# A change to a kernel

A Trainium2 kernel in Tile for eight cores. Each change is traced through the code before it is run; then its result is given, and at the end why.

## The inputs

From the reference program:

~~~python
D_MODEL = 1024
BATCH = 1
SEQ = 512
DEPTH = 2
F32 = jnp.float32
CTX_LEN = 256
GRID_W = 64
BRANCH_WIDTH = D_MODEL // 2
N_BRANCH = 3
POOL_GROUPS = 4
POOL_WINDOWS = (2, 4, 8, 16)
POOL_WIDTH = BRANCH_WIDTH
POOL_GDIM = POOL_WIDTH // POOL_GROUPS
M_HEADS = 4
M_HDIM = BRANCH_WIDTH // M_HEADS
M_WIDTH = M_HEADS * M_HDIM
M_CHUNK = 128
A_HDIM = 64
A_Q_HEADS = BRANCH_WIDTH // A_HDIM
A_KV_HEADS = A_Q_HEADS // 4
A_GROUP = A_Q_HEADS // A_KV_HEADS
A_Q_WIDTH = A_Q_HEADS * A_HDIM
A_KV_WIDTH = A_KV_HEADS * A_HDIM
WINDOW = 128
A_BLOCK = 128
ROPE_BASE = 10000.0
ROPE_PAIRS = A_HDIM // 4
D_FF = ((8 * D_MODEL + 3 * 256 - 1) // (3 * 256)) * 256
SPLIT_SIZES = (POOL_WIDTH, M_WIDTH, M_WIDTH, M_WIDTH, M_WIDTH, 2 * M_HEADS, 2 * M_HEADS,
               A_Q_WIDTH, A_KV_WIDTH, A_KV_WIDTH, N_BRANCH * D_MODEL)
IN_WIDTH = sum(SPLIT_SIZES)
DN_ALPHA = (2 * DEPTH) ** 0.25
DN_BETA = (8 * DEPTH) ** -0.25
LN_EPS = 1e-5
_drawn_inputs = setup_float32
def setup_float32(seed: int = 0) -> dict:
    key = jax.random.key(0)
    ks = jax.random.split(key, 24)
    L = DEPTH
    def nrm(k, shape, s):
        return jax.random.normal(k, shape, F32) * s
    return {
        'x': nrm(ks[0], (BATCH, SEQ, D_MODEL), 1.0),
        'c': nrm(ks[1], (BATCH, D_MODEL), 1.0),
        'ctx': nrm(ks[2], (BATCH, CTX_LEN, D_MODEL), 1.0),
        'c_ctx': nrm(ks[3], (D_MODEL,), 1.0),
        'w_mod': nrm(ks[4], (L, D_MODEL, 6 * D_MODEL), 0.5 * D_MODEL ** -0.5),
        'b_mod': nrm(ks[5], (L, 6 * D_MODEL), 0.01),
        'w_in': nrm(ks[6], (L, D_MODEL, IN_WIDTH), D_MODEL ** -0.5),
        'pool_w': nrm(ks[7], (L, POOL_GROUPS, POOL_GDIM, POOL_GDIM), POOL_GDIM ** -0.5),
        'pool_scale': 1.0 + nrm(ks[8], (L, POOL_WIDTH), 0.02),
        'm_b_i': nrm(ks[9], (L, 2, M_HEADS), 0.1),
        'm_b_f': jnp.linspace(3.0, 6.0, M_HEADS, dtype=F32) + nrm(ks[10], (L, 2, M_HEADS), 0.1),
        'm_norm_w': 1.0 + nrm(ks[11], (L, M_WIDTH), 0.02),
        'attn_sink': nrm(ks[12], (L, A_KV_HEADS, A_GROUP), 0.5),
        'w_branch': nrm(ks[13], (L, N_BRANCH, BRANCH_WIDTH, D_MODEL), BRANCH_WIDTH ** -0.5),
        'w_out': nrm(ks[14], (L, D_MODEL, D_MODEL), DN_BETA * D_MODEL ** -0.5),
        'ln1_g': 1.0 + nrm(ks[15], (L, D_MODEL), 0.02),
        'ln1_b': nrm(ks[16], (L, D_MODEL), 0.02),
        'ln2_g': 1.0 + nrm(ks[17], (L, D_MODEL), 0.02),
        'ln2_b': nrm(ks[18], (L, D_MODEL), 0.02),
        'w_ffn_gate': nrm(ks[19], (L, D_MODEL, D_FF), D_MODEL ** -0.5),
        'w_ffn_up': nrm(ks[20], (L, D_MODEL, D_FF), D_MODEL ** -0.5),
        'w_ffn_down': nrm(ks[21], (L, D_FF, D_MODEL), DN_BETA * D_FF ** -0.5),
    }
def setup_float32(seed=0):
    import zlib
    import numpy as np
    out = dict(_drawn_inputs(seed))
    spreads = {}
    factors = {'ctx': 3.78,
     'c_ctx': 3.193,
     'b_mod': 8.0,
     'pool_scale': 37.85,
     'm_b_i': 25.349,
     'm_norm_w': 60.675,
     'attn_sink': 64.0}
    for name, (base, spread) in spreads.items():
        noise = np.random.default_rng([zlib.crc32(name.encode()), seed]).standard_normal(out[name].shape)
        drawn = base * np.exp(spread * noise) if base else spread * noise
        out[name] = __import__('jax').numpy.asarray(drawn.astype(out[name].dtype))
    for name, factor in factors.items():
        out[name] = (out[name] * factor).astype(out[name].dtype)
    return out
def setup_inputs():
    return {k: jnp.asarray(v).astype(jnp.bfloat16) for k, v in setup_float32(0).items()}
~~~

## The kernel

This version passes the check below. Parts that the changes do not touch are left out, as marked.

~~~python
import numpy as np
import ml_dtypes
import concourse.bass as bass
from concourse import mybir
CORES = ("core_a", "core_b", "hbm")
F32 = mybir.dt.float32
BF = mybir.dt.bfloat16
A = mybir.AluOpType
AF = mybir.ActivationFunctionType
ALPHA = 4.0 ** 0.25
EPS = 1e-5
GROUP = [list(range(8))]
NEG = -1.0e30
# ... lines 14 to 24 left out
    return np.ascontiguousarray(np.asarray(a, dtype=np.float32).astype(ml_dtypes.bfloat16))
def _tables():
# ... lines 27 to 50 left out
    t["av"] = np.concatenate([avx, avc], axis=1).astype(np.float32)
    t["cf"] = np.concatenate([ident, ident[:, ::-1], triF, triB, np.ones((128, 128)), id38, pm], axis=1).astype(np.float32)
    inv = 10000.0 ** (-np.arange(16, dtype=np.float64) / 16)
    row = np.repeat(np.arange(8), 64)
    col = np.tile(np.arange(64), 8)
    cos = np.zeros((64, 512)); sin = np.zeros((64, 512))
    for d in range(64):
        ax, half, f = d // 32, (d % 32) // 16, d % 16
        ang = (row if ax == 0 else col) * inv[f]
        cos[d] = np.cos(ang)
        sin[d] = np.sin(ang) * (-1.0 if half == 0 else 1.0)
    t["rope"] = _bf(np.concatenate([np.tile(cos, (2, 1)), np.tile(sin, (2, 1))], axis=1))
    bands = np.zeros((8, 128, 5 * 128))
    for r in range(8):
        w = (2, 4, 8, 16)[r // 2]
        T = 384
        P = np.zeros((T, T))
        for tt in range(T):
            lo, hi = max(tt - w // 2, 0), min(tt - w // 2 + w, T)
            P[lo:hi, tt] = 1.0 / (hi - lo)
        P -= np.eye(T)
        bands[r, :, 0:128] = P[0:128, 0:128]
        bands[r, :, 128:256] = P[128:256, 128:256]
        bands[r, :, 256:384] = P[256:384, 256:384]
# ... lines 75 to 81 stand in the diff
    for par in range(2):
        qx = 256 * par + np.arange(256)
        qc = 128 * par + np.arange(128)
        o = 0
        for d in range(2):
            for b in range(6):
# ... lines 88 to 99 stand in the diff
                    j = 2 * par + s
                    seq = 2 + j if d == 0 else 5 - j
                else:
                    seq = par if d == 0 else 1 - par
                selb[par, 32 * d + seq, (d * 3 + s) * 128:(d * 3 + s + 1) * 128] = 1.0
                oneh[par, :, (d * 3 + s) * 12 + 6 * d + seq] = 1.0
    t["mk"] = _bf(mk)
    t["selb"] = selb.astype(np.float32)
    t["oneh"] = oneh.astype(np.float32)
    return t
def kernel(tc, ins, outs):
    nc = tc.nc
    V, S, PE, G, SP = nc.vector, nc.scalar, nc.tensor, nc.gpsimd, nc.sync
    tb = {k: nc.inline_tensor(v, name="tb_" + k) for k, v in _tables().items()}
    pid = SP.partition_id()
    ppid = PE.partition_id()
    ppar = PE.snap(ppid % 2)
    vpid = V.partition_id()
    with (
        tc.sbuf_pool(name="const", bufs=1) as cp,
        tc.sbuf_pool(name="wts", bufs=1) as wp,
        tc.sbuf_pool(name="act", bufs=1) as ap_,
        tc.sbuf_pool(name="sm", bufs=2) as sp_,
        tc.psum_pool(name="psA", bufs=4) as psA,
        tc.psum_pool(name="psB", bufs=2) as psB,
    ):
        def ps(shape=(128, 512), dt=F32):
            return psA.tile(list(shape), dt, name="ps", tag="ps")
# ... lines 128 to 137 left out
        SP.dma_start(out=c2[:, :, 0], in_=ins["c"][0].rearrange("(p j) -> p j", p=128))
        SP.dma_start(out=c2[:, :, 1], in_=ins["c_ctx"].rearrange("(p j) -> p j", p=128))
# ... lines 140 to 156 left out
        def hold(t):
            if HOLD[0] is not None:
                v = t[0:1]
                while len(v.shape) > 2:
                    v = v[:, 0]
                V.tensor_copy(v[:, 0:1], HOLD[0])
        xin = {}
        def load_x(s, nm, eng):
            d = STR[s]
            t = ap_.tile([128, d["F"]], BF, name=f"xin{s}", tag=f"xb{s}")
            for g in range(d["ng"]):
                eng.dma_start(out=t[g * d["tn"]:(g + 1) * d["tn"], :], in_=ins[nm][0][:, g * d["F"]:(g + 1) * d["F"]])
            xin[s] = t
        av = cp.tile([128, 256], F32, name="av")
        cbf = cp.tile([128, 576], BF, name="cbf")
        load_x("x", "x", S)
        S.dma_start(out=av[:], in_=tb["av"][:, :])
        wmA = load_mod(0, 0, 2, ["bigA"])
        fetch_mod(wmA)
        load_x("c", "ctx", G)
        S.dma_start(out=cbf[:], in_=tb["cbf"][:, :])
        IDB, SWAP, MPREV, MNEXT, SEL = (cbf[:, 0:128], cbf[:, 128:256], cbf[:, 256:384], cbf[:, 384:512], cbf[:, 512:576])
        cf = cp.tile([128, 5 * 128 + 76], F32, name="cf")
        IDF, JF, TRIF, TRIB, ONES = (cf[:, i * 128:(i + 1) * 128] for i in range(5))
        I38, PM = cf[0:38, 640:678], cf[0:38, 678:716]
        STR["x"]["AV"], STR["c"]["AV"] = av[:, 0:128], av[:, 128:256]
        def win_parts(l):
            w = {}
            wr = ins["w_in"][l].rearrange("(k p) c -> p k c", p=128)
            h, kv = pid // 2, pid // 4
            def part(nm, pieces):
                t = wp.tile([128, 8, sum(n for _, n in pieces)], BF, name=f"{nm}_{l}", tag=nm)
                o = 0
                hold(t)
                for off, n in pieces:
                    SP.dma_start(out=t[:, :, o:o + n], in_=wr[:, :, off if isinstance(off, slice) else bass.ds(off, n)])
                    o += n
                w[nm] = t
            def first():
                part("wA", [(pid * 64, 64), (kv * 64 + 3216, 64), (h * 128 + 1536, 128), (slice(2560, 2576), 16)])
                b16 = wp.tile([128, 16], BF, name=f"b16{l}")
# ... lines 198 to 211 stand in the diff
        T_ = {}
        def load_tables():
            for nm, shape, dt, src in (
                ("rope", [128, 1024], BF, tb["rope"][:, :]),
                ("bands", [128, 640], BF, tb["bands"][bass.ds(pid, 1), :, :].rearrange("o p f -> (o p) f")),
                ("selb", [38, 768], F32, tb["selb"][bass.ds(pid % 2, 1), :, :].rearrange("o p f -> (o p) f")),
                ("oneh", [128, 72], F32, tb["oneh"][bass.ds(pid % 2, 1), :, :].rearrange("o p f -> (o p) f")),
                ("mk", [128, 2 * 1792], BF, tb["mk"][bass.ds(pid % 2, 1), :, :].rearrange("o p f -> (o p) f")),
            ):
                T_[nm] = cp.tile(shape, dt, name=nm)
                hold(T_[nm])
                SP.dma_start(out=T_[nm][:], in_=src)
        def load_mid(l, w):
            wb = ins["w_branch"][l]
            def ld(nm, shape, src, rows=slice(0, 128)):
                t = wp.tile(shape, BF, name=f"{nm}_{l}", tag=nm)
                hold(t[rows])
                SP.dma_start(out=t[rows], in_=src)
                w[nm] = t
            ld("pw", [128, 4, 128], ins["pool_w"][l].rearrange("g c d -> c g d"))
            sc4 = wp.tile([128, 8], BF, name=f"sc4_{l}", tag="sc4")
            hold(sc4)
            SP.dma_start(out=sc4[:, 0:4], in_=ins["pool_scale"][l].rearrange("(g p) -> p g", p=128))
            SP.dma_start(out=sc4[:, 4:8], in_=ins["m_norm_w"][l].rearrange("(g p) -> p g", p=128))
            w["sc4"] = sc4
            ld("w0r", [128, 4, 128], wb[0].rearrange("(h p) c -> p h c", p=128))
            ld("w1", [128, 4, 128], wb[1].rearrange("(h p) c -> p h c", p=128))
            ld("w2", [128, 8, 128], wb[2].rearrange("(h p) c -> p h c", p=64), slice(64, 128))
            ld("wo", [128, 8, 128], ins["w_out"][l].rearrange("(h p) c -> p h c", p=128))
        def load_ln(l, w):
            for nm in ("ln1_g", "ln1_b", "ln2_g", "ln2_b"):
                for s in ("x", "c") if l == 0 else ("x",):
                    d = STR[s]
                    t = wp.tile([128, d["F"]], BF, name=f"{nm}{s}_{l}", tag=nm + s)
                    hold(t)
                    for g in range(d["ng"]):
                        SP.dma_start(out=t[g * d["tn"]:(g + 1) * d["tn"], :], in_=ins[nm][l:l + 1, g * d["F"]:(g + 1) * d["F"]].to_broadcast([d["tn"], d["F"]]))
                    w[nm + s] = t
        def prep_mid(l, w, after):
            sc4f = wp.tile([128, 8], F32, name=f"sc4f_{l}", tag="sc4f")
            V.tensor_copy(sc4f[0:1, 0:1], after)
            V.tensor_copy(sc4f[:], w["sc4"][:])
# ... lines 254 to 261 stand in the diff
            pwT = wp.tile([128, 512], BF, name=f"pwT_{l}", tag="pwT")
            S.copy(pwT[:], pT[:, 0:512])
            w0p = wp.tile([64, 8, 128], BF, name=f"w0p_{l}", tag="w0p")
            for hf in range(2):
                q = ps((64, 512))
                for r in range(4):
                    rr = hf * 4 + r
                    PE.matmul(q[:, r * 128:(r + 1) * 128], lhsT=pwT[:, rr * 64:(rr + 1) * 64], rhs=w0s[:, rr // 2, :], start=True, stop=True)
                S.copy(w0p[:, hf * 4:hf * 4 + 4, :], q[:].rearrange("p (r c) -> p r c", r=4))
            w["w0p"], w["w1s"] = w0p, w1s
        def load_ffn(l, w):
            g = wp.tile([128, 8, 352], BF, name=f"wg_{l}", tag="wg")
            u = wp.tile([128, 8, 352], BF, name=f"wu_{l}", tag="wu")
            d = wp.tile([128, 8, 3, 128], BF, name=f"wd_{l}", tag="wd")
            for t in (g, u, d):
                hold(t)
            SP.dma_start(out=g[:], in_=ins["w_ffn_gate"][l].rearrange("(k p) c -> p k c", p=128))
            SP.dma_start(out=u[:], in_=ins["w_ffn_up"][l].rearrange("(k p) c -> p k c", p=128))
            src = ins["w_ffn_down"][l].rearrange("(r f) c -> f r c", r=8)
            for b in range(3):
                n = 128 if b < 2 else 96
                SP.dma_start(out=d[0:n, :, b, :], in_=src[b * 128:b * 128 + n, :, :])
# ... lines 284 to 297 stand in the diff
        V.tensor_copy(dum[:, 14:15], dum[:, bass.ds(vpid, 1)])
        S.activation(dum[:, 13:14], dum[:, 12:13], AF.Tanh)
        c2t = sp_.tile([128, 16], F32, name="c2t")
        S.activation(c2t[:], c2[:].rearrange("p j t -> p (j t)"), AF.Tanh, scale=0.5)
        c2s = cp.tile([128, 8, 2], BF, name="c2s")
        c2u = sp_.tile([128, 16], F32, name="c2u")
        V.scalar_tensor_tensor(c2u[:], c2t[:], 1.0, c2[:].rearrange("p j t -> p (j t)"), A.add, A.mult)
        V.tensor_scalar(c2s[:].rearrange("p j t -> p (j t)"), c2u[:], 0.5, None, A.mult)
        def exchange(o, i, pat, kind="repeat"):
            with tc.collective(replica_groups=GROUP, shared_outs=[o], sems=1) as cc:
                (recv,) = cc.sems
                inc = cc.remote_dma_broadcast_einops(o, i, remote_sem=recv, **{kind: pat})
                cc.wait_inc(recv, inc, acquire=[o])
        def modulation(l, wb, nb, nm):
            ws, bmod = wb[0], wb[1]
            jn = 8 // len(ws)
            p = ps((128, 2 * nb))
# ... lines 315 to 321 stand in the diff
            exchange(ma[:], mine[:], "R p f -> S p R f")
            return ma[:].rearrange("p r (b t) -> p (r b) t", b=nb)
        def mod_scale(mv):
            V.tensor_scalar(mv, mv, 1.0, None, A.add)
            return mv
        def mod_gate(l, nm, view, base):
            g = cp.tile([128, 2], F32, name=f"{nm}_{l}")
            V.tensor_scalar(g[:], view[:, bass.ds(vpid + base, 1), :].rearrange("p o t -> p (o t)"), 0.5, None, A.mult)
            return g
        def pow_rstd(r):
            G.tensor_tensor(r, r, mhalf[0:r.shape[0], :], A.pow)
        def stats(src, d):
            bs = sp_.tile([128, 6], F32, name="lnbs")
            V.bn_stats(bs[:], src)
            mv = sp_.tile([128, 2], F32, name="lnmv")
            V.bn_aggr(mv[:], bs[:])
            V.scalar_tensor_tensor(mv[:, 1:2], mv[:, 0:1], mv[:, 0:1], mv[:, 1:2], A.mult, A.add)
            p = ps((128, 2))
            PE.matmul(p[:, 0:2], lhsT=d["AV"], rhs=mv[:], start=True, stop=True)
# ... lines 341 to 343 left out
            V.scalar_tensor_tensor(r[:], s2[:, 0:1], s2[:, 0:1], s2[:, 1:2], A.mult, A.subtract)
            V.tensor_scalar(r[:], r[:], -1.0, EPS, A.mult, A.add)
            pow_rstd(r[:])
            return s2[:, 0:1], r[:]
        def ln_norm(s, src):
            d = STR[s]
            mu, r = stats(src[:], d)
            xn = ap_.tile([128, d["F"]], BF, name="xn", tag=f"xb{s}")
# ... lines 352 to 377 left out
        def gather_h(mines, name):
# ... lines 379 to 387 left out
            with tc.collective(replica_groups=GROUP, shared_outs=outs_, sems=1) as cc:
                (recv,) = cc.sems
                inc = 0
                for o_, i_ in zip(outs_, ins_):
                    inc += cc.remote_dma_broadcast_einops(o_, i_, remote_sem=recv, repeat="R p k t -> S p k R t")
# ... lines 393 to 411 left out
        SP.dma_start(out=cf[:], in_=tb["cf"][:, :])
# ... lines 413 to 419 left out
        for l in range(2):
            last = l == 1
            w = W[l]
            streams = ("x",) if last else ("x", "c")
            NQ = 256 if last else 384
            nslot = 2 if last else 3
            def xr(k):
                return hT["x"][:, slot("x", k), :]
            def cr(k):
                return hT["c"][:, slot("c", k), :]
            def proj(wt, c0, rhs_fn, n):
                p = ps((128, 512))
                for k in range(8):
                    PE.matmul(p[:, 0:n], lhsT=wt[:, k, c0:c0 + 128], rhs=rhs_fn(k), start=k == 0, stop=k == 7)
                return p
            fill = []
            tg = ap_.tile([128, 3, 768], F32, name="tg", tag="tg")
            oT = ap_.tile([128, 384], F32, name="oT")
# ... lines 438 to 447 left out
            def q_proj(c0):
                p = ps((128, 512))
                for k in range(8):
                    PE.matmul(p[:, 0:256], lhsT=w["wQO"][:, k, c0:c0 + 128], rhs=qx(k), start=k == 0, stop=k == 7)
                if not last:
                    for k in range(8):
                        PE.matmul(p[:, 256:384], lhsT=w["wQO"][:, k, c0:c0 + 128], rhs=qc(k), start=k == 0, stop=k == 7)
                return p
            def o_fill():
                p = q_proj(128)
                S.activation(oT[:, 0:NQ], p[:, 0:NQ], AF.Tanh, scale=0.5)
            def filler():
                if fill:
                    fill.pop(0)()
            pvv = ap_.tile([128, 6, 257], BF, name="pvv")
            G.memset(pvv[:, :, 256:257], 1.0)
            gt = ap_.tile([128, 12, 8], F32, name="gt")
            b16v = w["b16"][:].rearrange("p (t d h) -> p d t h", t=2, d=2)
            for b in range(6):
                p = ps((128, 512))
                for k in range(8):
                    lt = hT["x"][:, slot("x", k), b * 128:(b + 1) * 128] if b < 4 else hT["c"][:, slot("c", k), (b - 4) * 128:(b - 3) * 128]
                    PE.matmul(p[:, 0:272], lhsT=lt, rhs=w["wA"][:, k, :], start=k == 0, stop=k == 7)
                S.copy(pvv[:, b, 0:256], p[:, 0:256])
                if b < 4:
                    f, bb = 2 + b, 11 - b
                else:
                    f, bb = b - 4, 7 - (b - 4)
                V.tensor_tensor(
                    gt[:, f:bb + 1:bb - f, :].rearrange("p d (t h) -> p d t h", t=2),
                    p[:, 256:272].rearrange("p (t d h) -> p d t h", t=2, d=2),
                    b16v, A.add)
# ... lines 480 to 510 stand in the diff
            PE.matmul(rp[:], lhsT=apad[:, 0, :], rhs=IDF, start=True, stop=False)
            PE.matmul(rp[:], lhsT=apad[:, 1, :], rhs=JF, start=False, stop=True)
            msc = sp_.tile([38, 128], F32, name="msc")
            V.tensor_tensor_scan(msc[:], rp[:], zz[:], 0.0, A.max, A.max)
            dg = sp_.tile([38, 38], F32, name="dg")
            V.tensor_scalar(dg[:], I38, msc[:, 127:128], None, A.mult)
            r12 = ap_.tile([128, 2, 512], F32, name="r12", tag="rr")
            r1, r2 = r12[:, 0, :], r12[:, 1, :]
# ... lines 519 to 527 stand in the diff
            V.tensor_tensor(pmx[:], pp[:], PM, A.mult)
            pre = sp_.tile([38, 1], F32, name="pre")
# ... lines 530 to 551 stand in the diff
            V.tensor_tensor(em[:, 0:6], mcp[:, 0:6], Bc[:, 0:6], A.subtract)
            V.tensor_tensor(em[:, 6:12], mcp[:, 32:38], Bc[:, 6:12], A.subtract)
            emo = sp_.tile([128, 6, 12], F32, name="emo")
            G.tensor_tensor(emo[:], em[:].unsqueeze(1).to_broadcast([128, 6, 12]), T_["oneh"][:].rearrange("p (a b) -> p a b", a=6), A.mult)
            em6s = sp_.tile([128, 6], F32, name="em6s")
# ... lines 557 to 565 stand in the diff
                def go():
                    p = ps((64, 512))
                    bands = T_["bands"]
                    for j in range(nb):
                        srcs = [(j, 0 if j == 0 else (2 if j == nb - 1 else 1))]
                        if j > 0:
                            srcs.append((j - 1, 3))
                        if j < nb - 1:
                            srcs.append((j + 1, 4))
                        for i, (sb, bi) in enumerate(srcs):
                            PE.matmul(p[:, j * 128:(j + 1) * 128], lhsT=pvv[:, tb0 + sb, 0:64], rhs=bands[:, bi * 128:(bi + 1) * 128], start=i == 0, stop=i == len(srcs) - 1)
                    S.copy(ubA[0:64, o:o + nb * 128], p[:, 0:nb * 128])
                return go
            fill.append(pool_fill(0, 4, 0))
            if not last:
                fill.append(pool_fill(512, 2, 4))
            fill.append(o_fill)
            for s in streams:
                for i in range(3):
                    fill.append(gate_fill(i, s))
            ablk = [(0, j, True) for j in range(4)] + ([] if last else [(512, j, False) for j in range(2)])
# ... lines 587 to 593 stand in the diff
                n = 256
                if isx:
                    for kb in (j - 1, j, j + 1):
                        if kb < 0 or kb > 3:
                            continue
                        PE.matmul(sp2[:, n:n + 128], lhsT=q, rhs=kk[:, kb * 128:(kb + 1) * 128], start=True, stop=kb == j)
                        if kb != j:
# ... lines 601 to 714 stand in the diff
                for f in WP1[1:]:
                    f()
                load_ln(0, w)
            else:
                mB = mod1[:, 16:48, :]
            g1 = mod_gate(l, "g1", mB, 0)
            g2 = mod_gate(l, "g2", mB, 24)
            sc2 = mod_scale(mB[:, 16:24, :])
            sh2 = mB[:, 8:16, :]
            Y = {}
# ... lines 725 to 738 stand in the diff
                    PE.matmul(p[:, 0:n], lhsT=w["w1s"][:, h, :], rhs=UM[:, 2 * h:2 * h + 2, mo:mo + n // 2], start=h == 0, stop=h == 3)
                pb.append(p)
                y01 = ap_.tile([128, 2, 512], F32, name="y01", tag="rr")
                y2 = ap_.tile([128, 512], F32, name="y2", tag="XD")
                y3 = sp_.tile([128, 512], F32, name="y3", tag="tm")
                for i, gi in enumerate((0, 2, 1)):
                    yo = y01[:, i, 0:n] if i < 2 else y2[:, 0:n]
                    V.scalar_tensor_tensor(yo, tg[:, gi, o:o + n], 1.0, pb[i][:, 0:n], A.add, A.mult)
                    if i == 1:
                        G.tensor_tensor(y3[:, 0:n], y01[:, 0, 0:n], y01[:, 1, 0:n], A.add)
                yb = ap_.tile([128, n], BF, name="yb", tag=f"xb{s}")
                V.tensor_tensor(yb[:], y3[:, 0:n], y2[:, 0:n], A.add)
                Yt = ap_.tile([128, 8, n], BF, name="Y", tag="bigB" if s == "x" else "UM")
                exchange(Yt[:], yb[:], "R p f -> S p R f")
                Y[s] = Yt
            def send(s, sb):
                d = STR[s]
                rc = ap_.tile([128, 8, d["tn"]], BF, name="rc", tag=f"rc{s}")
                exchange(rc[:], sb[:], "R p S t -> S p R t", "rearrange")
                return rc
            def col_out(s, steps, o, n, sb, gcol):
                p = ps()
                tn, gi = STR[s]["tn"], STR[s]["ti"]
                for i, (a, b) in enumerate(steps):
                    PE.matmul(p[:, 0:n], lhsT=a, rhs=b, start=i == 0, stop=i == len(steps) - 1)
                V.tensor_scalar(sb[:, o // tn:(o + n) // tn, :], p[:, 0:n].rearrange("p (s t) -> p s t", t=tn), gcol[:, gi:gi + 1], None, A.mult)
            def post_norm(s, rc, xprev, gn, bn, out_dt):
# ... lines 766 to 774 left out
                mu, rs = stats(r, d)
# ... lines 776 to 801 left out
                hid = ap_.tile([128, 3, n], BF, name=f"hid{ci}", tag=("qkr", "XD", "kT")[ci])
# ... lines 803 to 842 left out
~~~

## The check

Each version is built for the chip and then run in the instruction-level simulator with its race detector on. The run must end, and the outputs must be finite and agree with the reference within bounds. A version can fail by a data race, a semaphore race, a deadlock, NaN or inf, wrong values, a read of memory that it has not written, or a refusal by the build. The simulator fills memory that was never written with NaN and refuses most reads of bytes that still belong to an earlier tile. Tile gives a tile its slot at its first write; tiles of one tag take their slots in the order in which the code first writes them, while other ready work may be reordered; a deadlock over slots is found when the kernel is built.

## Change 1, to the kernel above

~~~diff
--- before.py
+++ after.py
@@ -75,7 +75,7 @@
         bands[r, :, 384:512] = P[0:128, 128:256]
         bands[r, :, 512:640] = P[256:384, 128:256]
     t["bands"] = _bf(bands)
-    mk = np.zeros((2, 128, 2 * (4 * 256 + 2 * 384)))
+    mk = np.full((2, 128, 2 * (4 * 256 + 2 * 384)), -NEG)
     selb = np.zeros((2, 38, 6 * 128))
     oneh = np.zeros((2, 128, 6 * 12))
     s6 = np.zeros((2, 38, 6))
@@ -88,12 +88,12 @@
                 if b < 4:
                     tt = 128 * b + i
                     ok = (tt[:, None] <= qx[None, :]) if d == 0 else (tt[:, None] >= qx[None, :])
-                    mk[par, :, o:o + 256] = np.where(ok, 0.0, NEG)
+                    mk[par, :, o:o + 256] = np.where(ok, -NEG, NEG)
                     o += 256
                 else:
                     tt = 128 * (b - 4) + i
                     ok = (tt[:, None] <= qc[None, :]) if d == 0 else (tt[:, None] >= qc[None, :])
-                    mk[par, :, o + 256:o + 384] = np.where(ok, 0.0, NEG)
+                    mk[par, :, o + 256:o + 384] = np.where(ok, -NEG, NEG)
                     o += 384
             for s in range(3):
                 if s < 2:
@@ -198,14 +198,13 @@
                 SP.dma_start(out=b16[:, 0:8], in_=ins["m_b_i"][l].flatten().unsqueeze(0).to_broadcast([128, 8]))
                 SP.dma_start(out=b16[:, 8:16], in_=ins["m_b_f"][l].flatten().unsqueeze(0).to_broadcast([128, 8]))
                 w["b16"] = b16
+                nsk = wp.tile([1, 1], BF, name=f"nsk{l}")
+                SP.dma_start(out=nsk[:], in_=ins["attn_sink"][l].flatten().unsqueeze(0)[:, bass.ds(pid, 1)])
+                w["sink"] = nsk
                 part("wQK", [(pid * 64 + 2576, 64), (kv * 64 + 3088, 64)])
             def second():
                 part("wK", [(h * 128 + 1024, 128)])
                 part("wQO", [(h * 128 + 512, 128), (h * 128 + 2048, 128)])
-                nsk = wp.tile([128, 1], BF, name=f"nsk{l}")
-                hold(nsk)
-                SP.dma_start(out=nsk[:], in_=ins["attn_sink"][l].flatten().unsqueeze(0)[:, bass.ds(pid, 1)].to_broadcast([128, 1]))
-                w["sink"] = nsk
             def third():
                 part("wG", [(pid * 128 + 3344 + i * 1024, 128) for i in range(3)])
             return w, first, second, third
@@ -254,8 +253,8 @@
             w1s = wp.tile([128, 4, 128], BF, name=f"w1s_{l}", tag="w1s")
             w0s = wp.tile([128, 4, 128], BF, name=f"w0s_{l}", tag="w0s")
             for g in range(4):
-                G.tensor_scalar(w1s[:, g, :], w["w1"][:, g, :], sc4f[:, 4 + g:5 + g], 0.5, A.mult, A.mult)
-                G.tensor_scalar(w0s[:, g, :], w["w0r"][:, g, :], sc4f[:, g:g + 1], None, A.mult)
+                V.tensor_scalar(w1s[:, g, :], w["w1"][:, g, :], sc4f[:, 4 + g:5 + g], 0.5, A.mult, A.mult)
+                V.tensor_scalar(w0s[:, g, :], w["w0r"][:, g, :], sc4f[:, g:g + 1], None, A.mult)
             pT = ps((128, 512), BF)
             for g in range(4):
                 PE.transpose(pT[:, g * 128:(g + 1) * 128], w["pw"][:, g, :], IDB)
@@ -284,14 +283,18 @@
             w["g"], w["u"], w["d"] = g, u, d
         apad = cp.tile([128, 2, 38], F32, name="apad")
         G.memset(apad[:], 0.0)
+        zz12 = cp.tile([128, 6], F32, name="zz12")
+        G.memset(zz12[:], 0.0)
         zz = cp.tile([38, 128], F32, name="zz")
         G.memset(zz[:], 0.0)
         negM = cp.tile([38, 128], F32, name="negM")
         G.memset(negM[:], 0.0)
         mhalf = cp.tile([128, 1], F32, name="mhalf")
         G.memset(mhalf[:], -0.5)
-        ones2 = cp.tile([1, 2], BF, name="ones2")
+        ones2 = cp.tile([1, 128], BF, name="ones2")
         G.memset(ones2[:], 1.0)
+        ebase = cp.tile([128, 12], F32, name="ebase")
+        G.memset(ebase[:], float(np.e))
         dum = cp.tile([1, 16], BF, name="dum")
         G.memset(dum[:], 0.0)
         V.tensor_copy(dum[:, 15:16], dum[:, bass.ds(vpid // 2, 1)])
@@ -315,7 +318,7 @@
             for b in range(nb):
                 for j in range(8):
                     PE.matmul(p[:, b * 2:b * 2 + 2], lhsT=ws[j // jn][:, j % jn, b * 128:(b + 1) * 128], rhs=c2s[:, j, :], start=j == 0, stop=False)
-                PE.matmul(p[:, b * 2:b * 2 + 2], lhsT=bmod[:, b * 128:(b + 1) * 128], rhs=ones2[:], start=False, stop=True)
+                PE.matmul(p[:, b * 2:b * 2 + 2], lhsT=bmod[:, b * 128:(b + 1) * 128], rhs=ones2[:, 0:2], start=False, stop=True)
             mine = cp.tile([128, 2 * nb], F32, name=f"modmine{nm}")
             V.tensor_copy(mine[:], p[:, 0:2 * nb])
             ma = cp.tile([128, 8, 2 * nb], F32, name=f"modall{nm}")
@@ -480,31 +483,37 @@
             gs = sp_.tile([128, 12, 2], F32, name="gs")
             V.tensor_copy(gs[:], gt[:].rearrange("p s (t h) -> p s t h", t=2)[:, :, :, bass.ds(vpid // 2, 1)].rearrange("p s t o -> p s (t o)"))
             ab = sp_.tile([128, 12], F32, name="ab")
-            V.scalar_tensor_tensor(ab[:], gs[:, :, 1], -1.0, gs[:, :, 1], A.mult, A.max)
+            V.scalar_tensor_tensor(ab[:], gs[:, :, 1], -1.0, gs[:, :, 1], A.mult, A.min)
+            S.activation(dum[:, 0:1], ones2[:, 0:1], AF.Ln)
             ex = sp_.tile([128, 12], F32, name="ex")
-            S.activation(ex[:], ab[:], AF.Exp, scale=-1.0)
+            G.tensor_tensor(ex[:], ebase[:], ab[:], A.pow)
             lg = sp_.tile([128, 12], F32, name="lg")
             S.activation(lg[:], ex[:], AF.Ln, bias=1.0)
+            S.activation(dum[:, 1:2], lg[0:1, 0:1], AF.Exp)
             lf = sp_.tile([128, 12], F32, name="lf")
             V.scalar_tensor_tensor(lf[:], gs[:, :, 1], 0.0, lg[:], A.min, A.subtract)
             qk = ap_.tile([128, 512], BF, name="qk", tag="qk")
             qkr = ap_.tile([128, 768], BF, name="qkr", tag="qkr")
             px = proj(w["wQK"], 0, xr, 512)
             S.copy(qk[:], px[:])
+            pc = proj(w["wQK"], 0, cr, 256)
+            S.copy(qkr[:, 512:768], pc[:, 0:256])
             bp = ps((128, 12))
-            lfv = lf[:].rearrange("p (d s) -> p d s", d=2)
             bpv = bp[:, 0:12].rearrange("p (d s) -> p d s", d=2)
             PE.matmul(bp[:, 0:12], lhsT=ONES, rhs=apad[:, 0, 8:20], start=True, stop=False, skip_group_check=True)
+            kT = ap_.tile([128, 768], BF, name="kT", tag="kT")
+            p = proj(w["wK"], 0, xr, 512)
+            S.copy(kT[:, 0:512], p[:, 0:512])
+            lfp = sp_.tile([128, 2, 6], F32, name="lfp")
+            for d in range(2):
+                V.tensor_tensor_scan(lfp[:, d, :], lf[:, d * 6:d * 6 + 6], zz12[:, 0:6], 0.0, A.add, A.add)
             PE.matmul(bp[:, 0:6], lhsT=TRIF, rhs=lf[:, 0:6], start=False, stop=False, skip_group_check=True)
             PE.matmul(bp[:, 6:12], lhsT=TRIB, rhs=lf[:, 6:12], start=False, stop=False, skip_group_check=True)
-            for s in range(1, 6):
-                PE.matmul(bpv[:, :, s:6], lhsT=ONES, rhs=lfv[:, :, 0:6 - s], start=False, stop=s == 5, skip_group_check=True)
+            PE.matmul(bpv[:, :, 1:6], lhsT=ONES, rhs=lfp[:, :, 0:5], start=False, stop=True, skip_group_check=True)
             Bc = sp_.tile([128, 12], F32, name="Bc")
             V.tensor_copy(Bc[:], bp[:, 0:12])
             V.tensor_tensor(apad[:, 0, 0:6], gs[:, 0:6, 0], Bc[:, 0:6], A.subtract)
             V.tensor_tensor(apad[:, 1, 32:38], gs[:, 6:12, 0], Bc[:, 6:12], A.subtract)
-            pc = proj(w["wQK"], 0, cr, 256)
-            S.copy(qkr[:, 512:768], pc[:, 0:256])
             sw = ps((128, 512))
             PE.matmul(sw[:], lhsT=SWAP, rhs=qk[:], start=True, stop=True)
             rp = ps((38, 128))
@@ -519,9 +528,6 @@
             V.tensor_tensor(r1, px[:], T_["rope"][:, 0:512], A.mult)
             V.tensor_tensor(r2, sw[:], T_["rope"][:, 512:1024], A.mult)
             G.tensor_tensor(qkr[:, 0:512], r1, r2, A.add)
-            kT = ap_.tile([128, 768], BF, name="kT", tag="kT")
-            p = proj(w["wK"], 0, xr, 512)
-            S.copy(kT[:, 0:512], p[:, 0:512])
             pp = ps((38, 38))
             PE.matmul(pp[:], lhsT=ONES[0:38, 0:38], rhs=dg[:], start=True, stop=True)
             pmx = sp_.tile([38, 38], F32, name="pmx")
@@ -530,22 +536,22 @@
             V.reduce_max(pre[:], pmx[:], axis=mybir.AxisListType.X)
             V.tensor_scalar(negM[0:6, :], msc[0:6, :], pre[0:6, :], -1.0, A.max, A.mult)
             V.tensor_scalar(negM[32:38, :], msc[32:38, ::-1], pre[32:38, :], -1.0, A.max, A.mult)
-            kk = ap_.tile([64, 768], BF, name="kk")
-            for o, n in ((512, 256), (0, 512)):
-                p = ps((64, 512))
-                PE.matmul(p[:, 0:n], lhsT=SEL, rhs=qkr[:, o:o + n], start=True, stop=True)
-                S.copy(kk[:, o:o + n], p[:, 0:n])
-            p = proj(w["wK"], 0, cr, 256)
-            S.copy(kT[:, 512:768], p[:, 0:256])
             XD = ap_.tile([128, 2, 384], F32, name="XD", tag="XD")
             for d in range(2):
                 xp = ps((128, 384))
                 for s in range(nslot):
                     PE.matmul(xp[:, s * 128:(s + 1) * 128], lhsT=T_["selb"][:, (d * 3 + s) * 128:(d * 3 + s + 1) * 128], rhs=negM[:], start=True, stop=True)
                 V.tensor_copy(XD[:, d, 0:nslot * 128], xp[:, 0:nslot * 128])
+            p = proj(w["wK"], 0, cr, 256)
+            S.copy(kT[:, 512:768], p[:, 0:256])
             p = q_proj(0)
             qT = ap_.tile([128, 384], BF, name="qT")
             S.copy(qT[:, 0:NQ], p[:, 0:NQ])
+            kk = ap_.tile([64, 768], BF, name="kk")
+            for o, n in ((512, 256), (0, 512)):
+                p = ps((64, 512))
+                PE.matmul(p[:, 0:n], lhsT=SEL, rhs=qkr[:, o:o + n], start=True, stop=True)
+                S.copy(kk[:, o:o + n], p[:, 0:n])
             mcp = ps((128, 38))
             PE.matmul(mcp[:], lhsT=negM[:], rhs=I38, start=True, stop=True)
             em = sp_.tile([128, 12], F32, name="em")
@@ -557,9 +563,8 @@
             V.reduce_sum(em6s[:], emo[:], axis=mybir.AxisListType.X)
             em6 = sp_.tile([128, 6], F32, name="em6")
             S.activation(em6[:], em6s[:], AF.Exp)
-            nskf = sp_.tile([128, 2], F32, name="nskf")
-            V.tensor_copy(nskf[:, 0:1], w["sink"][:])
-            V.tensor_scalar(nskf[:, 1:2], w["sink"][:], -1.0, None, A.mult)
+            snk8 = sp_.tile([1, 1], BF, name="snk8")
+            V.tensor_scalar(snk8[:], w["sink"][:], 8.0, None, A.mult)
             ubA = ap_.tile([128, 768], BF, name="ubA", tag="ubA")
             ubM = ap_.tile([128, 384], BF, name="ubM", tag="ubM")
             def pool_fill(o, nb, tb0):
@@ -587,7 +592,7 @@
             st_ = {}
             def a1(i):
                 o, j, isx = ablk[i]
-                sp2 = psB.tile([128, 640], F32, name="sp2")
+                sp2 = psB.tile([128, 641], F32, name="sp2")
                 q = qkr[0:64, o + j * 128:o + (j + 1) * 128]
                 PE.matmul(sp2[:, 0:256], lhsT=q, rhs=kk[:, 512:768], start=True, stop=True)
                 kbs = [4, 5]
@@ -601,114 +606,152 @@
                             PE.matmul(sp2[:, n:n + 128], lhsT=IDB, rhs=MPREV if kb < j else MNEXT, start=False, stop=True)
                         kbs.append(kb)
                         n += 128
+                PE.matmul(sp2[:, n:n + 1], lhsT=ones2[:], rhs=snk8[:], start=True, stop=True)
                 mx = sp_.tile([128, 1], F32, name="mx")
-                V.reduce_max(mx[:], sp2[:, 0:n], axis=mybir.AxisListType.X)
+                V.reduce_max(mx[:], sp2[:, 0:n + 1], axis=mybir.AxisListType.X)
                 nm = sp_.tile([128, 1], F32, name="nm")
-                V.tensor_scalar(nm[:], mx[:], -0.125, nskf[:, 1:2], A.mult, A.min)
-                P = sp_.tile([128, 640], F32, name="P")
-                rs = sp_.tile([128, 2], F32, name="rs")
-                S.activation(P[:, 0:n], sp2[:, 0:n], AF.Exp, bias=nm[:], scale=0.125, accum_out=rs[:, 0:1])
-                S.activation(rs[:, 1:2], nskf[:, 0:1], AF.Exp, bias=nm[:])
-                sm = sp_.tile([128, 2], F32, name="smx")
-                V.tensor_tensor(sm[:, 0:1], rs[:, 0:1], rs[:, 1:2], A.add)
-                V.reciprocal(sm[:, 1:2], sm[:, 0:1])
-                Pn = sp_.tile([128, 640], BF, name="Pn")
-                G.tensor_scalar(Pn[:, 0:n], P[:, 0:n], sm[:, 1:2], None, A.mult)
-                st_[i] = [Pn, kbs, n]
+                V.tensor_scalar(nm[:], mx[:], -0.125, None, A.mult)
+                P = sp_.tile([128, 641], BF, name="P")
+                rs = sp_.tile([128, 1], F32, name="rs", bufs=4)
+                S.activation(P[:, 0:n + 1], sp2[:, 0:n + 1], AF.Exp, bias=nm[:], scale=0.125, accum_out=rs[:])
+                V.reciprocal(rs[:], rs[:])
+                st_[i] = [P, kbs, n, rs]
             def a2(i):
-                Pn, kbs, n = st_[i]
+                P, kbs, n, rs = st_[i]
                 tp = ps((128, 640), BF)
                 for c in range(n // 128):
-                    PE.transpose(tp[:, c * 128:(c + 1) * 128], Pn[:, c * 128:(c + 1) * 128], IDB)
+                    PE.transpose(tp[:, c * 128:(c + 1) * 128], P[:, c * 128:(c + 1) * 128], IDB)
                 PT = sp_.tile([128, 640], BF, name="PT")
                 S.copy(PT[:, 0:n], tp[:, 0:n])
                 st_[i].append(PT)
             def a3(i):
+                P, kbs, n, rs, PT = st_[i]
+                avp = ps((128, 64))
+                for c in range(n // 128):
+                    PE.matmul(avp[:, 0:64], lhsT=PT[:, c * 128:(c + 1) * 128], rhs=pvv[:, kbs[c], 64:128], start=c == 0, stop=c == n // 128 - 1)
+                osb = sp_.tile([128, 64], BF, name="osb")
+                V.tensor_scalar(osb[:], avp[:, 0:64], rs[:], None, A.mult)
+                st_[i].append(osb)
+            def a4(i):
                 o, j, isx = ablk[i]
-                Pn, kbs, n, PT = st_[i]
-                avp = ps((128, 128))
-                for c in range(n // 128):
-                    PE.matmul(avp[64:128, 0:128], lhsT=pvv[:, kbs[c], 64:128], rhs=PT[:, c * 128:(c + 1) * 128], start=c == 0, stop=c == n // 128 - 1)
-                V.tensor_copy(ubA[64:128, o + j * 128:o + (j + 1) * 128], avp[64:128, 0:128])
+                osb = st_[i][-1]
+                op = ps((128, 128))
+                PE.matmul(op[64:128, :], lhsT=osb[:], rhs=IDB, start=True, stop=True)
+                V.tensor_copy(ubA[64:128, o + j * 128:o + (j + 1) * 128], op[64:128, :])
             PX = ap_.tile([128, 6, 2, 384], BF, name="PX", tag="PX")
             SC_ = float(128 ** -0.5)
             offm = [0, 256, 512, 768, 1024, 1408]
             mord = [4, 5, 0, 1, 2, 3]
-            def m1(b):
+            mkv = T_["mk"][:].rearrange("p (d f) -> p d f", d=2)
+            def m1(b, eng):
                 wq = 256 if (b < 4 or last) else 384
                 s = ps((128, 384))
                 PE.matmul(s[:, 0:wq], lhsT=kT[:, b * 128:(b + 1) * 128], rhs=qT[:, 0:wq], start=True, stop=True)
-                tm = sp_.tile([128, 2, 384], F32, name="tm", tag="tm")
+                if b >= 4 and last:
+                    tm = XD
+                else:
+                    tm = sp_.tile([128, 2, 384], F32, name="tm", tag="tm")
+                    eng.tensor_tensor(tm[:, :, 0:wq], XD[:, :, 0:wq], mkv[:, :, offm[b]:offm[b] + wq], A.min)
+                E = sp_.tile([128, 2, 384], BF, name="E", tag="E")
                 for d in range(2):
                     if b < 4:
                         seq = 2 + b if d == 0 else 5 - b
                     else:
                         seq = b - 4 if d == 0 else 1 - (b - 4)
-                    acol = apad[:, d, 32 * d + seq:32 * d + seq + 1]
-                    mo = d * 1792 + offm[b]
-                    V.scalar_tensor_tensor(tm[:, d, 0:wq], XD[:, d, 0:wq], acol, T_["mk"][:, mo:mo + wq], A.add, A.min)
-                E = sp_.tile([128, 2, 384], BF, name="E", tag="E")
-                S.activation(E[:, :, 0:wq], tm[:, :, 0:wq], AF.Exp)
+                    S.activation(E[:, d, 0:wq], tm[:, d, 0:wq], AF.Exp, bias=apad[:, d, 32 * d + seq:32 * d + seq + 1])
                 V.scalar_tensor_tensor(PX[:, b, :, 0:wq], s[:, 0:wq].unsqueeze(1).to_broadcast([128, 2, wq]), SC_, E[:, :, 0:wq], A.mult, A.mult)
-            na = len(ablk)
-            for i in range(max(na + 2, 6)):
-                if i < na:
-                    a1(i)
-                if i < 6:
-                    m1(mord[i])
-                filler()
-                if 0 <= i - 1 < na:
-                    a2(i - 1)
-                if 0 <= i - 2 < na:
-                    a3(i - 2)
+            R_ = {}
+            def ro1():
+                hp = psB.tile([128, 2, 512], F32, name="hp", tag="sp2")
+                for sl in range(nslot):
+                    blks = [4, 5, 0, 1, 2, 3] if sl < 2 else [4, 5]
+                    for d in range(2):
+                        j = sl * 2 + d
+                        o = hp[:, j // nslot, (j % nslot) * 129:(j % nslot) * 129 + 129]
+                        for i, b in enumerate(blks):
+                            PE.matmul(o, lhsT=PX[:, b, d, sl * 128:(sl + 1) * 128], rhs=pvv[:, b, 128:257], start=i == 0, stop=i == len(blks) - 1)
+                nq = sp_.tile([128, 6], F32, name="nq")
+                nq3 = nq[:, 0:2 * nslot].rearrange("p (b j) -> p b j", b=2)
+                V.tensor_copy(nq3, hp[:, :, 128:128 + nslot * 129:129])
+                dn = sp_.tile([128, 6], F32, name="dn")
+                nv, dv = nq[:, 0:2 * nslot], dn[:, 0:2 * nslot]
+                V.scalar_tensor_tensor(dv, nv, -1.0, nv, A.mult, A.max)
+                dsv = dv.rearrange("p (s d) -> p s d", d=2)
+                V.tensor_tensor(dsv, dsv, em6[:].rearrange("p (d s) -> p s d", d=2)[:, 0:nslot, :], A.max)
+                V.reciprocal(dv, dv)
+                hf3 = sp_.tile([128, 3, 128], F32, name="hf3", tag="tm")
+                hs3 = sp_.tile([128, 3, 128], F32, name="hs3", tag="tm")
+                mvs = sp_.tile([128, 3, 2], F32, name="hmv")
+                for sl in range(nslot):
+                    j = sl * 2
+                    S.activation(hf3[:, sl, :], hp[:, j // nslot, (j % nslot) * 129:(j % nslot) * 129 + 128], AF.Copy, scale=dn[:, j:j + 1])
+                for sl in range(nslot):
+                    j = sl * 2 + 1
+                    V.scalar_tensor_tensor(hs3[:, sl, :], hp[:, j // nslot, (j % nslot) * 129:(j % nslot) * 129 + 128], dn[:, j:j + 1], hf3[:, sl, :], A.mult, A.add)
+                    st = sp_.tile([128, 6], F32, name="hst")
+                    V.bn_stats(st[:], hs3[:, sl, :])
+                    V.bn_aggr(mvs[:, sl, :], st[:])
+                R_["v"] = (hs3, mvs)
+            def ro2():
+                hs3, mvs = R_["v"]
+                rst = sp_.tile([128, 3], F32, name="hrst")
+                V.tensor_scalar(rst[:, 0:nslot], mvs[:, 0:nslot, 1], EPS, None, A.add)
+                G.tensor_tensor(rst[:, 0:nslot], rst[:, 0:nslot], mhalf[:].to_broadcast([128, nslot]), A.pow)
+                tpo = ps((128, 384), BF)
+                for sl in range(nslot):
+                    hn = sp_.tile([128, 128], BF, name="hn", bufs=3)
+                    V.tensor_scalar(hn[:], hs3[:, sl, :], mvs[:, sl, 0:1], rst[:, sl:sl + 1], A.subtract, A.mult)
+                    PE.transpose(tpo[:, sl * 128:(sl + 1) * 128], hn[:], IDB)
+                V.scalar_tensor_tensor(ubM[:, 0:NQ], oT[:, 0:NQ], 1.0, tpo[:, 0:NQ], A.add, A.mult)
             UA = ap_.tile([128, 8, 768], BF, name="UA", tag="bigA")
             UM = ap_.tile([128, 8, 384], BF, name="UM", tag="UM")
-            UW = 512 if last else 768
-            exchange(UA[:, :, 0:UW], ubA[:, 0:UW], "R p f -> S p R f")
-            hps = []
-            for sl in range(nslot):
-                hp = psB.tile([128, 2, 129], F32, name="hp", tag="sp2") if sl < 2 else ps((128, 2, 129))
-                blks = [4, 5, 0, 1, 2, 3] if sl < 2 else [4, 5]
-                for d in range(2):
-                    for i, b in enumerate(blks):
-                        PE.matmul(hp[:, d, :], lhsT=PX[:, b, d, sl * 128:(sl + 1) * 128], rhs=pvv[:, b, 128:257], start=i == 0, stop=i == len(blks) - 1)
-                hps.append(hp)
-            nq = sp_.tile([128, 2, 3], F32, name="nq")
-            dn = sp_.tile([128, 2, 3], F32, name="dn")
-            for sl in range(nslot):
-                V.tensor_copy(nq[:, :, sl], hps[sl][:, :, 128])
-            nqv, dnv = nq[:, :, 0:nslot], dn[:, :, 0:nslot]
-            V.scalar_tensor_tensor(dnv, nqv, -1.0, nqv, A.mult, A.max)
-            V.tensor_tensor(dnv, dnv, em6[:].rearrange("p (d s) -> p d s", d=2)[:, :, 0:nslot], A.max)
-            V.reciprocal(dnv, dnv)
-            hss, hfs = [], []
-            hf3 = sp_.tile([128, 3, 128], F32, name="hf3", tag="tm")
-            hs3 = sp_.tile([128, 3, 128], F32, name="hs3", tag="tm")
-            mvs = sp_.tile([128, 3, 2], F32, name="hmv")
-            for sl in range(nslot):
-                hf = hf3[:, sl, :]
-                S.activation(hf, hps[sl][:, 0, 0:128], AF.Copy, scale=dn[:, 0, sl:sl + 1])
-                hfs.append(hf)
-            for sl in range(nslot):
-                hs = hs3[:, sl, :]
-                V.scalar_tensor_tensor(hs, hps[sl][:, 1, 0:128], dn[:, 1, sl:sl + 1], hfs[sl], A.mult, A.add)
-                st = sp_.tile([128, 6], F32, name="hst")
-                V.bn_stats(st[:], hs)
-                V.bn_aggr(mvs[:, sl, :], st[:])
-                hss.append(hs)
-            rst = sp_.tile([128, 3], F32, name="hrst")
-            V.tensor_scalar(rst[:, 0:nslot], mvs[:, 0:nslot, 1], EPS, None, A.add)
-            G.tensor_tensor(rst[:, 0:nslot], rst[:, 0:nslot], mhalf[:].to_broadcast([128, nslot]), A.pow)
-            tpo = ps((128, 384), BF)
-            for sl in range(nslot):
-                hn = sp_.tile([128, 128], BF, name="hn", bufs=3)
-                V.tensor_scalar(hn[:], hss[sl], mvs[:, sl, 0:1], rst[:, sl:sl + 1], A.subtract, A.mult)
-                PE.transpose(tpo[:, sl * 128:(sl + 1) * 128], hn[:], IDB)
-            V.scalar_tensor_tensor(ubM[:, 0:NQ], oT[:, 0:NQ], 1.0, tpo[:, 0:NQ], A.add, A.mult)
+            m1(4, V)
+            a1(0)
+            m1(5, G)
+            filler()
+            m1(0, V)
+            a1(1)
+            a2(0)
+            m1(1, G)
+            filler()
+            a3(0)
+            m1(2, V)
+            a2(1)
+            a1(2)
+            m1(3, G)
+            filler()
+            a4(0)
+            a3(1)
+            a2(2)
+            a1(3)
+            ro1()
+            filler()
+            a4(1)
+            a3(2)
+            a2(3)
+            filler()
+            a4(2)
+            ro2()
             exchange(UM[:, :, 0:NQ], ubM[:, 0:NQ], "R p f -> S p R f")
+            a3(3)
+            filler()
+            a4(3)
+            exchange(UA[:, :, 0:512], ubA[:, 0:512], "R p f -> S p R f")
+            if not last:
+                a1(4)
+                filler()
+                a1(5)
+                a2(4)
+                a2(5)
+                filler()
+                a3(4)
+                a3(5)
+                a4(4)
+                a4(5)
+                exchange(UA[:, :, 512:768], ubA[:, 512:768], "R p f -> S p R f")
             while fill:
                 filler()
-            prep_mid(l, w, PX[0:1, 3, 0, 0:1])
+            prep_mid(l, w, PX[0:1, 1, 0, 0:1])
             if l == 0:
                 mB = modulation(0, wmB, 4, "0b")
                 HOLD[0] = None
@@ -725,14 +768,11 @@
             for s in streams:
                 o, n = STR[s]["o"], STR[s]["T"]
                 pb = []
-                p = ps()
+                p, p2 = ps(), ps()
                 for r in range(8):
                     PE.matmul(p[:, 0:n], lhsT=w["w0p"][:, r, :], rhs=UA[0:64, r, o:o + n], start=r == 0, stop=r == 7)
-                pb.append(p)
-                p = ps()
-                for r in range(8):
-                    PE.matmul(p[:, 0:n], lhsT=w["w2"][64:128, r, :], rhs=UA[64:128, r, o:o + n], start=r == 0, stop=r == 7)
-                pb.append(p)
+                    PE.matmul(p2[:, 0:n], lhsT=w["w2"][64:128, r, :], rhs=UA[64:128, r, o:o + n], start=r == 0, stop=r == 7)
+                pb += [p, p2]
                 p = ps()
                 for h in range(4):
                     mo = 0 if s == "x" else 256
~~~

### Trace

1. Hunks in diff order.
   - `mk` fills with +1e30 and masks become +1e30/-1e30.
   - `nsk` shrinks to [1,1], loses its hold and moves into `first()`.
   - `w1s`/`w0s` scaling moves from G to V.
   - New constants: `zz12` [128,6], `ones2` widened to [1,128], `ebase` [128,12]. `modulation` slices `ones2[:, 0:2]`.
   - Gate section: `ab` becomes -|f|, exp becomes a G pow, Ln/Exp dummies write `dum`, and the five `bpv` matmuls become a scan plus one matmul. `pc`, `kT`, `kk` move.
   - Attention: the sink becomes a column of `sp2` [128,641]; `P` is bf16 and unnormalised; `a3` yields [query, 64] and `a4` turns it.
   - `m1` masks on V or G, with the bias in ACT. Readout becomes `ro1`/`ro2` with `hp` [128,2,512] in tag `sp2`.
   - The `UA` exchange splits in two, `UM` goes first. Branch 0 and 2 matmuls interleave over `p` and `p2`.

2. Mask values. Old: min(XD + a, 0 or -1e30). New: `A.min` of XD with +1e30 or -1e30, then Exp with bias `apad` column. Allowed: exp(XD + a). Masked: exp(-1e30 + a), which is 0. Does losing the cap at 0 matter? `negM` is minus a running maximum that covers every allowed a, so the exponent is at most rounding above 0. Finite either way.
   For `b >= 4 and last`, `tm = XD` with no mask. Columns `o:o + 256` of those blocks were 0 before, so unmasked is right, and wq = 256 while XD is written in 0:256.
   `mkv` splits 3584 into 2 by 1792; b=5 gives 1408+384 = 1792, exactly the end. All G operands (`tm`, `XD`, `mkv`) lie in SBUF, so the Trainium skill's bar on GpSimd touching PSUM is respected.

3. Gate arithmetic. `ebase ** ab` is e^(-|f|), in (0,1], so `AF.Ln` with bias 1 gives log(1+e^-|f|). `lf` = min(f,0) - lg, as before. `ebase`, `ones2`, `zz12` are memset ahead of use. `dum[:, 0:1]` and `dum[:, 1:2]` are [1,1] writes into a tile already memset.

4. Prefix sums. The old loop added lf slot k-s into slot k for s=1..5. Now `lfp[:, d, :]` is the scan ((lf + state) + 0) from 0.0; column k-1 holds lf 0..k-1. `bpv[:, :, 1:6]` receives `lfp[:, :, 0:5]`: slot 1 gets lf0, slot 3 gets lf0+lf1+lf2, slot 5 gets lf0..lf4. Equal.
   The first `bp` matmul has start=True over all 12 columns; all the rest accumulate. The `kT` projection in between has its own `ps` bank, so its start flag cannot clear those bits.

5. PSUM slots of `ps`, 4 of them. Order: `px`, `pc`, `bp`, kT's `p`, then `sw`. `px` lives on until `r1`. Can `sw` get a slot? `pc` was finished by `S.copy(qkr[:, 512:768], ...)` earlier in order. `rp` takes kT's slot, whose copy also precedes, and `pp` takes one freed by `Bc` or `sw`. No request depends on a later reader.

6. Sink column. `snk8` is 8·sink, exact in bf16; `scale=0.125` restores it. The matmul has lhsT [1,128], rhs [1,1], output [128,1] at n. Edge x block: n=256+2·128=512; middle: 640; context: 256. The 641 columns are 2564 bytes, two banks, as 2560 was. Column 640 is in the second bank, and each matmul stays in one bank. Does its start=True spoil an open group? Every mask accumulation `start=False, stop=True` comes before it, and the Trainium skill says first_mm clears bits, not data.
   `nsk` is written by the SP DMA in `first()` under `w["sink"]`, the name that `snk8` reads; its tile name is unique per layer, so no slot wait arises.

7. Normalisation. `accum_out=rs[:]` sums n+1 columns, the sink included, into fp32; the reciprocal is applied in `a3` per query partition. `PT` [key, query] as lhsT with `pvv[:, kbs[c], 64:128]` gives [query, 64], and n // 128 leaves out the sink. `a4`: lhsT `osb` [128,64], rhs `IDB`, gives [64,128] at partitions 64:128. Correct orientation.

8. SBUF rotation. `P` has 2 slots: `a1(2)` needs P0, which `a2(0)` read before; `a1(3)` needs P1, read by `a2(1)`. `PT`: `a2(2)` follows `a3(0)`, `a2(3)` follows `a3(1)`. `osb`: `a3(1)` follows `a4(0)`; the pair `a3(4)`, `a3(5)` follows `a4(3)`. `rs` has 4 slots and rs0 is read before `a1(4)`. Tag `tm`: m1 tiles, then `hf3` and `hs3`, two slots, both freed after `ro2` and before `y3`. No cycle.

9. Readout. nslot=3: j = 0..5, banks 0,0,0,1,1,1, columns to 387 of 512. nslot=2: j = 0..3, two per bank. Groups run one after another, so a later start=True touches no unfinished sum. `ro1` comes after `m1(3)`, the last of six blocks, and slot 2 reads only blocks 4 and 5, whose 256:384 were written.
   The slice `hp[:, :, 128:128 + nslot * 129:129]` deserves numbers. nslot=2: 128:386:129, two elements. nslot=3: 128:515:129, with the stop past 512. Is it refused? The elements named are 128, 257, 386, all inside; indexing described as NumPy-like trims the stop and yields 3, matching `nq3` [128,2,3]. A strict stop check would refuse it, and no printed line decides that.
   `nq` order is s·2+d; `em6` is rearranged from (d s) to (s d), matching.

10. `oT` before `ro2`. Layer 0 fillers: after `m1(5)` pool x, after `m1(1)` pool c, after `m1(3)` `o_fill`. Layer 1: pool, then `o_fill`. Both precede `ro2`, and both pool writes of `ubA[0:64]` precede their exchanges.

11. Exchanges. `UM` ships after `ro2`; `UA` 0:512 after `a4(3)`; 512:768 after `a4(5)`, only in layer 0. The ranges are disjoint, each has its own collective and semaphore, and every core issues them in the same order. Layer 1 reads only stream x, 0:512.

12. Tail. `p` and `p2` are two banks, so w0p on rows 0:64 and w2 on 64:128 write different banks. The Trainium skill warns of two row tiles sharing a bank; separate tiles avoid that. With the third `p`, 3 of 4 slots are live, and `pb` order is still w0, w2, w1. `prep_mid` on V takes SBUF inputs and fp32 column scalars; `PX[0:1, 1, 0, 0:1]` was written by `m1(1)`.

13. Weighing. No race, cycle or wrong index was found. The riskiest new access is the strided `hp` read with stop 515, closed by its last element 386 under NumPy-like slicing; a refusal by the build is the leftover risk. The forecast is a pass.

Verdict before the run: it passes the check (chance of passing: 77 in 100).

### Result

The version was refused by the build.

~~~text
AssertionError: tensor_tensor on nc.gpsimd: min with in0 dt.float32, in1 dt.bfloat16 and out dt.float32 has no Pool-engine datapath: with a floating-point out the Pool engine runs only pow, or add, subtract and mult on floating-point inputs (neuron-cc: NCC_IBIR766 "the Pool engine only supports pow/add/subtract/mult for float TensorTensor", or NCC_IXCG966 / NCC_IXCG083 when in0 is a 32- or 64-bit integer); use nc.vector.tensor_tensor
~~~

## Trying a fix

The message refuses a `min` on `nc.gpsimd` with in0 float32, in1 bfloat16 and out float32. That is `eng.tensor_tensor(tm..., XD..., mkv..., A.min)` inside `m1`: `XD` and `tm` are F32, `mk` is BF. Layer 0 calls `m1(4, V)` and then `m1(5, G)`, so the second call is the first to ask it of the Pool engine; `m1(1, G)` and `m1(3, G)` ask the same. For `tensor_tensor` with a floating-point out that engine has only pow, add, subtract and mult. The line that set it off is the new `A.min` on a passed engine. A repair can mask with one of those ops. `A.add` does so if the table holds 0 where allowed, and -1e30 where masked. Moving the op to V would cure it too, but gives up the split over V and G.

~~~diff
--- before.py
+++ after.py
@@ -76,5 +76,5 @@
         bands[r, :, 512:640] = P[256:384, 128:256]
     t["bands"] = _bf(bands)
-    mk = np.full((2, 128, 2 * (4 * 256 + 2 * 384)), -NEG)
+    mk = np.zeros((2, 128, 2 * (4 * 256 + 2 * 384)))
     selb = np.zeros((2, 38, 6 * 128))
     oneh = np.zeros((2, 128, 6 * 12))
@@ -89,10 +89,10 @@
                     tt = 128 * b + i
                     ok = (tt[:, None] <= qx[None, :]) if d == 0 else (tt[:, None] >= qx[None, :])
-                    mk[par, :, o:o + 256] = np.where(ok, -NEG, NEG)
+                    mk[par, :, o:o + 256] = np.where(ok, 0.0, NEG)
                     o += 256
                 else:
                     tt = 128 * (b - 4) + i
                     ok = (tt[:, None] <= qc[None, :]) if d == 0 else (tt[:, None] >= qc[None, :])
-                    mk[par, :, o + 256:o + 384] = np.where(ok, -NEG, NEG)
+                    mk[par, :, o + 256:o + 384] = np.where(ok, 0.0, NEG)
                     o += 384
             for s in range(3):
@@ -652,5 +652,5 @@
                 else:
                     tm = sp_.tile([128, 2, 384], F32, name="tm", tag="tm")
-                    eng.tensor_tensor(tm[:, :, 0:wq], XD[:, :, 0:wq], mkv[:, :, offm[b]:offm[b] + wq], A.min)
+                    eng.tensor_tensor(tm[:, :, 0:wq], XD[:, :, 0:wq], mkv[:, :, offm[b]:offm[b] + wq], A.add)
                 E = sp_.tile([128, 2, 384], BF, name="E", tag="E")
                 for d in range(2):
~~~

The message allows `add` on floating-point inputs. Allowed entries give `XD` + 0, exactly as under the min; masked ones stay near -1e30, so Exp gives 0. Shapes, tiles and the order of work do not change, so no space or slot risk is added. The refusal came before `ro1` was built, so the stop 515 of the `hp` slice on an axis of 512 may still be refused. That is the main risk left. Chance of passing: 77 in 100.

The patched version was refused by the build.

~~~text
IndexError: slice (Some(128), Some(515), Some(129)) for dimension 2 is out of range [0, 512] for [128, 2, 512]
~~~

### A second try, on top of the first

The first fault is gone: no Pool refusal returns, and a second one that it hid now shows. The message gives start 128, stop 515, step 129 on dimension 2 of [128, 2, 512]. That is `hp[:, :, 128:128 + nslot * 129:129]` in `ro1`, new in the change: layer 0 has nslot = 3, and 128 + 3·129 = 515, above 512. The elements wanted, 128, 257 and 386, all lie inside, but the stop is checked and not trimmed, the risk that step 9 left open. A repair can use a stop just past the last element: 128 + (nslot - 1)·129 + 1 = nslot·129. That is 387 for three slots, and 258 for two, giving 128 and 257. The other slices of `hp` end at 387 at most, and the stepped slice of `gt` ends at 12 of 12.

~~~diff
--- before.py
+++ after.py
@@ -673,5 +673,5 @@
                 nq = sp_.tile([128, 6], F32, name="nq")
                 nq3 = nq[:, 0:2 * nslot].rearrange("p (b j) -> p b j", b=2)
-                V.tensor_copy(nq3, hp[:, :, 128:128 + nslot * 129:129])
+                V.tensor_copy(nq3, hp[:, :, 128:nslot * 129:129])
                 dn = sp_.tile([128, 6], F32, name="dn")
                 nv, dv = nq[:, 0:2 * nslot], dn[:, 0:2 * nslot]
~~~

Stops 387 and 258 lie inside 512, and the slice still names 3 and 2 elements per bank, the shape of `nq3`. The same denominators are read, so nothing downstream changes. What stays untested is all that is built after this line: the rotation of tags `tm` and `sp2`, the split `UA` exchange, and then the simulator's race and value checks. The trace found none of them at fault, which makes a pass likely. Chance of passing: 83 in 100.

The patched version passed the check.

The pass confirms that the build takes `A.add` on GpSimd with these dtypes and the slice with stops 387 and 258, and that the outputs stay within bounds; the patched version was not run on a chip. The patch cures both faults. It gives up the ±1e30 table and the min, but keeps the split of the mask over Vector and GpSimd.

## Why change 1 failed

Two rules decide the case, and both come from the messages of the build. For `tensor_tensor` with a floating-point output, the Pool engine has no min. A stepped slice must have a stop no greater than the size of the dimension, even where its last element lies inside.

In the kernel before the change the min stood in `V.scalar_tensor_tensor(..., A.add, A.min)`, on Vector, and each `hp` was a tile of its own, read at the plain index 128.

On a chip. The build refuses this version, so no program exists and nothing reaches a chip.

The trace in hindsight. Step 2 went wrong. It closed the moved mask with "All G operands (`tm`, `XD`, `mkv`) lie in SBUF, so the Trainium skill's bar on GpSimd touching PSUM is respected." Only the memory was tested; that Pool has a min for an fp32 output was assumed. The diff shows the change of engine: `V.scalar_tensor_tensor` with `A.min` is replaced by `eng.tensor_tensor` with `A.min`, called with `G`. The other printed `G.tensor_tensor` calls use only add, mult and pow, which should have raised the question. Step 13 repeated the miss by naming the `hp` read as the riskiest access.

Step 9 counted the slice correctly and left a strict check open, but leaned on NumPy-like trimming, as step 13 did again. The first try's run showed that the check is strict. The stop could have been written just past the last element, as in the patched version, which removes the question.

To carry over. When an elementwise operation moves from Vector to GpSimd, check the ALU operation and the dtypes of both inputs and the output against what Pool executes, not only that the operands are in SBUF. For `tensor_tensor` with a floating-point output the message allows only pow, or add, subtract and mult on floating-point inputs. Keep the stop of a stepped slice at or below the size of the dimension; a stop just past the last element always is.
